# A change to a kernel

A Trainium2 kernel in raw Bass. Each change is traced through the code before it is run; then its result is given, and at the end why.

## The inputs

From the reference program:

~~~python
D_MODEL = 2048
BATCH = 1
SEQ = 256
DEPTH = 1
N_HEADS_ATTN = 8
HEAD_DIM = 128
N_IDX_HEADS = 16
IDX_DIM = 64
TOPK_MAX = 256
Q_BLOCK = 128
N_RET_HEADS = 8
RET_QK_DIM = 128
RET_V_DIM = 256
RET_CHUNK = 128
N_MEM = 256
N_MEM_HEADS = 4
MEM_HEAD_DIM = 256
D_FF = -(-8 * D_MODEL // (3 * 256)) * 256
ROPE_THETA = 10000.0
EPS = 1e-6
N_BRANCHES = 3
A_WIDTH = N_HEADS_ATTN * HEAD_DIM
IDX_Q_WIDTH = N_IDX_HEADS * IDX_DIM
RET_QK_WIDTH = N_RET_HEADS * RET_QK_DIM
RET_V_WIDTH = N_RET_HEADS * RET_V_DIM
MEM_WIDTH = N_MEM_HEADS * MEM_HEAD_DIM
COL_SIZES = (A_WIDTH, A_WIDTH, A_WIDTH, IDX_Q_WIDTH, IDX_DIM, N_IDX_HEADS,
             RET_QK_WIDTH, RET_QK_WIDTH, RET_V_WIDTH, RET_V_WIDTH, MEM_WIDTH, N_BRANCHES * D_MODEL)
COL_SPLITS = tuple(sum(COL_SIZES[:i + 1]) for i in range(len(COL_SIZES) - 1))
IN_COLS = sum(COL_SIZES)
DEPTH_2 = 2
N_A = DEPTH_2 // 2
N_B = DEPTH_2 - N_A
SSM_WIDTH = D_MODEL
SSM_GROUP = 16
SSM_GROUPS = SSM_WIDTH // SSM_GROUP
N_KV = 4
def setup_inputs(seed=0):
    out = dict(first_inputs(seed))
    for name, value in second_inputs(seed + 1).items():
        if name != "x":
            out[name + "_2"] = value
    return out
def setup_inputs(seed=0):
    import zlib
    import numpy as np
    out = dict(_drawn_inputs(seed))
    spreads = {}
    factors = {'g_mem': 6.442,
     'norm_g_2': 8.0,
     'mod_b_2': 8.0,
     'ssm_lam_re_2': 64.0,
     'ssm_lam_im_2': 3.712,
     'ssm_log_step_2': 4.01,
     'ssm_b_re_2': 5.117,
     'ssm_b_im_2': 4.981,
     'ssm_c_re_2': 5.218,
     'ssm_c_im_2': 5.082,
     'ssm_w_glu_2': 3.71,
     'ssm_b_glu_2': 8.0,
     'kv_norm_g_2': 8.0,
     'kv_mod_b_2': 8.0,
     'cmp_pe_2': 8.0,
     'cmp_w1_2': 2.725,
     'cmp_b1_2': 34.723,
     'cmp_b2_2': 64.0,
     'final_norm_g_2': 8.162}
    for name, (base, spread) in spreads.items():
        noise = np.random.default_rng([zlib.crc32(name.encode()), seed]).standard_normal(out[name].shape)
        drawn = base * np.exp(spread * noise) if base else spread * noise
        out[name] = __import__('jax').numpy.asarray(drawn.astype(out[name].dtype))
    for name, factor in factors.items():
        out[name] = (out[name] * factor).astype(out[name].dtype)
    return out
~~~

## The kernel

This version passes the check below. Parts that the changes do not touch are left out, as marked.

~~~python
from contextlib import ExitStack
import concourse.bass as bass
import numpy as np
from concourse import mybir
F32 = mybir.dt.float32
F32R = mybir.dt.float32r
I32 = mybir.dt.int32
ALU = mybir.AluOpType
ACT = mybir.ActivationFunctionType
AX = mybir.AxisListType.X
P = 128
S = 256
D = 2048
# ... lines 14 to 29 left out
RING, UNIT = 4, 2048
# ... lines 31 to 39 left out
PHASES = [
# ... lines 41 to 43 left out
    ("fo1", FF_PARTS[1], 8), ("su", 16, 8), ("sz", 16, 32), ("glu", 16, 8), ("so", 16, 8),
# ... lines 45 to 64 left out
    elif _with:
        _run += _list
        if _name == _with[0][0][-1]:
            ORDER += with_mods(_run, _with[0][1])
            _run = []
    else:
        ORDER += _list
    B0[_name], NB[_name] = BANKS, _banks
    BANKS += _banks
POS = {x: n for n, x in enumerate(ORDER)}
UNITS = len(ORDER)
STREAM_UNITS = -(-UNITS // RING) * RING
MIX_TURN = POS[("mod", MIX_PIECE + 1, 0)] - POS[("mod", MIX_PIECE, 0)]
MIX_BODY = ORDER[POS[("unit", "mix", 0)]:][:MIX_TURN]
def segment(phase):
    out = []
    for x in ORDER[POS[("unit", phase, 0)]:]:
        if x[0] == "unit" and x[1] != phase:
            break
        out += [x]
    return out
VECS = ["g_pre_mix", "g_mem", "g_pre_ffn", "norm0", "norm1", "kv_norm", "c", "b_glu", "d_skip"] + PIECES
V = {n: i for i, n in enumerate(VECS)}
SSM_CHUNKS, PAIRS = D // P, 4
SSM_BODY = 4
SSM_B, SSM_C = PAIRS * 2 * P, 2 * P
SSM_COLS = SSM_B + SSM_C
CONSTS_MADE = 6
LATE = 1533
SSM_AHEAD = 4
SSM_GELU0 = 1
TURN_F = 6.283185
MIX_GATES = (4, 10, 18, 24, 30, 38)
# ... lines 98 to 104 stand in the diff
def heads_in_turn(name, n, first=0):
    out = []
    for h in range(n + 2):
        out += [(name + "_logits", first + h)] * (h < n)
        out += [(name + "_turn", first + h - 1)] * (1 <= h <= n)
        out += [(name + "_values", first + h - 2)] * (h >= 2)
    return out
def spread(phase, tasks=()):
    out, done = [], 0
    units = segment(phase)
    n = sum(x[0] == "unit" for x in units)
    for step in units:
        out += [step]
        if step[0] == "unit":
            want = -(-len(tasks) * (step[2] + 1) // n)
            out += tasks[done:want]
            done = want
        elif step[2] == KT - 1:
            out += [("mod_turn", step[1], c) for c in range(4)]
    return out
def with_ropes(steps):
    out, due = [], []
    for s in steps:
        out += [s]
        if s[0] == "unit":
            out += due
            due = [("rope", s[1], s[2] // 2)] if s[2] % 2 or s[1] == "ik" else []
    return out + due
def mixer_steps():
    att = heads_in_turn("att", N_ATT)
    ret = [x for h in range(N_RET + 1) for x in [("ret_scores", h)] * (h < N_RET) + [("ret_values", h - 1)] * (h > 0)]
    idx = [("idx_w", 0)] + [("idx", h) for h in range(N_IDX)]
    topk = [("topk", t, r) for t in range(TT) for r in range(TOPK // 16)] + [("topk_end",)]
# ... lines 138 to 168 left out
BEFORE_S5_OUT = [("gate", "s5", j) for j in range(D // CHUNK)]
# ... lines 170 to 173 left out
for _steps in (MIXER, "mix", AFTER_MIX, OUT, BEFORE_FFN, *FFN_OUT, BEFORE_S5, "s5", BEFORE_S5_OUT, S5_OUT, NSA,
               BEFORE_NSA_OUT):
    if _steps == "s5":
        SSM_SIDE0 = _n
        _n += SSM_CHUNKS * PAIRS
# ... lines 179 to 201 left out
HI = []
# ... lines 203 to 222 left out
def program(nc, A, out, x_kept):
    with ExitStack() as ctx:
        def sb(name, shape):
            return ctx.enter_context(nc.sbuf_tensor(name, shape, F32))
# ... lines 227 to 234 left out
        def r32(ap):
            return bass.AP(tensor=fast[ap.tensor.name][:].tensor, offset=ap.offset, ap=ap.ap)
        def as32(ap):
            return r32(ap).bitcast(F32)
        ring = two_types("ring", [P, RING, UNIT])
        hi = two_types("hi", [P, RING, UNIT])
        arena = [two_types("arena_low", [P, ARENA[0] * 256]), two_types("arena_high", [P, ARENA[1] * 256])]
        work = sb("work", [P, 7, CHUNK])
        early = sb("early", [P, EARLY])
        perms = early[:, 0:2 * P].rearrange("p (k m) -> p k m", k=2)
        w_iw = early[:, 256:512].rearrange("p (k n) -> p k n", k=KT)
        ropes = early[:, 512:1536].rearrange("p (k t) -> p k t", k=4)
        selbias = early[:, 1536:2048].rearrange("p (t s) -> p t s", t=TT)
        ikT = early[:, 2048:2560].rearrange("p (h s) -> p h s", h=2)
        w_ng = early[:, 0:768].rearrange("p (k n) -> p k n", k=KT)
        cmp_w2 = early[:, 768:1024].rearrange("p (j n) -> p j n", j=2)
        b1_rows = early[:, 1024:1280].rearrange("p (j n) -> p j n", j=2)
        b2_row = early[:, 1280:1408]
        cmp_pe = early[:, 1408:1472].rearrange("p (j l) -> p j l", j=2)
        cmp_add = early[:, 1472:1502].rearrange("p (t n) -> p t n", t=TT)
        cmp_keep = early[:, 1502:1532].rearrange("p (t n) -> p t n", t=TT)
        b2_col = early[:, 1532:1533]
        hid = early[:, 1536:1656].rearrange("p (j n) -> p j n", j=2)
        kcT = early[:, 1656:1716]
        gates = early[:, 1720:1816].rearrange("p (t n) -> p t n", t=TT)
        v_tmp = early[:, 2048:2560].rearrange("p (g n) -> p g n", g=NKV)
        cst = sb("cst", [P, CST])
        ident = cst[:, 0:128]
        causal = cst[:, 128:640].rearrange("p (t s) -> p t s", t=TT)
        time_row = cst[:, 640:896]
        vecs = cst[:, 896:896 + len(VECS) * KT].rearrange("p (v c) -> p v c", c=KT)
        freq = cst[:, CST - 2:CST]
        ones = sb("ones", [P, P])
        modv = sb("modv", [P, len(PIECES), KT])
        gains = sb("gains", [P, 3, KT])
        c_act = sb("c_act", [P, KT])
        iw = sb("iw", [P, TT, N_IDX])
# ... lines 272 to 279 stand in the diff
            piece, at = (0, kb) if kb < ARENA[0] else (1, kb - ARENA[0])
            return arena[piece][:, at * 256:at * 256 + n]
        def tokens(kb, n=D):
            return area(kb, TT * n).rearrange("p (t n) -> p t n", t=TT)
        def feats(kb, n=KT):
            return area(kb, n * S).rearrange("p (c t) -> p c t", c=n)
        def pair(kb_hi, kb_lo, n=KT):
            return feats(kb_hi, n), feats(kb_lo, n)
        hT, memT, mem_in, x_in = pair(0, 16), pair(32, 48), tokens(64), tokens(80)
        mkT, mv, mqT, o_cT = feats(64, 8), tokens(72, 1024), feats(80, 8), pair(96, 104, 8)
        iqT, score, top = feats(32, 8), tokens(40, S), tokens(42, S)
        rqT, rkT, rv = feats(48, 8), feats(56, 8), tokens(64)
        decay = area(80, N_RET * S).rearrange("p (h t) -> p h t", h=N_RET)
        aqT, akT, av, o_aT = feats(32, 8), feats(40, 8), tokens(88, 1024), pair(48, 56, 8)
        o_bT, mixed, mixT = pair(32, 80), tokens(64), pair(0, 16)
        xr, y, xn, h2T = tokens(32), tokens(96), tokens(80), pair(0, 16)
        actT = pair(48, 48 + FF_PARTS[0], FF_PARTS[0])
        h3T, uT, zT = pair(0, 16), feats(48), pair(0, 64)
        cos_t, sin_t = [area(32, 1024), area(36, 1024)], [area(40, 1024), area(44, 1024)]
        ssm_in = area(96, 2 * SSM_COLS).rearrange("p (b n) -> p b n", b=2)
        ssm_c = area(106, 2 * 3 * P).rearrange("p (b k q c) -> p b k q c", b=2, k=3, q=PAIRS)
        ssm_tmp = area(109, 2 * P)
        yT = pair(80, 96)
        hkvT, hnT, cin = pair(0, 16), pair(64, 48), area(64, 4 * NKV * S).rearrange(
            "p (j h g t) -> p j h g t", j=2, h=2, g=NKV)
        ksT, kwT, vs, vw = feats(96, NKV), feats(100, NKV), tokens(104, 512), tokens(108, 512)
        qT, o_tok, oT = feats(0), tokens(16), pair(64, 48)
        zs = area(80, 2 * TT * CHUNK).rearrange("p (b t n) -> p b t n", b=2, t=TT)
        v_blocks = area(88, NKV * CHUNK).rearrange("p (g n) -> p g n", g=NKV)
        final_row, y_out = area(0, D), tokens(16)
        def halves(i):
            return work[:, i, :].rearrange("p (t s) -> p t s", t=2)
        prob, probT = (0, 1), (2, 3)
# ... lines 313 to 317 left out
        row, nsa_row, frac_t, abs_t = early[:, 0:D], area(80, D), early[:, 0:1024], early[:, 1024:2048]
# ... lines 319 to 329 left out
        ssm_buf = [ssm_bufs[3 * q:3 * q + 3] for q in range(PAIRS)]
        whole_t = cos_t
# ... lines 332 to 341 left out
        side_done = sem("side_done")
# ... lines 343 to 356 left out
        ssm_cmul, ssm_turns, ssm_whole, ssm_frac, ssm_trig = (
# ... lines 358 to 388 left out
        NORM_TO = {"mem": (memT, vecs[:, V["g_mem"], :], None), "x": (hT, vecs[:, V["g_pre_mix"], :], None),
                   "x1": (h2T, vecs[:, V["g_pre_ffn"], :], None),
                   "x2": (h3T, gains[:, 0, :], modv[:, PIECES.index("s5_shift"), :]),
                   "x3": (hkvT, gains[:, 1, :], modv[:, PIECES.index("kv_shift"), :])}
        S_MAG, S_TURN, S_KRE, S_KIM, S_NKIM = 0, 1, 2, 3, 4
        block = ctx.enter_context(nc.Block())
        @block.sync
        def _(sp):
# ... lines 397 to 400 left out
            with sp.Fori(1, STREAM_UNITS // RING) as turn:
                for s in range(2 * RING):
                    sp.wait_ge(units_done, turn * (2 * RING) + (s + 1 - 2 * RING))
                    sp.wait_ge(cut_done, turn * (2 * RING) + (s + 1 - 2 * RING))
                    sp.dma_start(halves_of_ring[:, s, :], A["stream"][bass.ds(turn * (2 * RING) + s, 1)]
# ... lines 406 to 411 left out
        def _(pe):
            def cut_half(phase, u, h, i=None, per=0):
                g = POS[("unit", phase, u)]
                value = 2 * g + h + 1
                pe.wait_ge(cut_done, value if i is None else i * (2 * per) + value)
# ... lines 417 to 427 left out
            def t_unit(phase, u, x, i=None, per=0, uses=0, own_bank=None):
                b, half = (B0[phase] + u // 2, (u % 2) * S) if own_bank is None else (own_bank, 0)
                for h in range(2):
                    slot = cut_half(phase, u, h, i, per)
                    if h == 0:
                        bank = free_bank(b, i, uses) if half == 0 else stream_bank(b)
                    for k in range(h * KT // 2, (h + 1) * KT // 2):
                        cols = slice(k * P, (k + 1) * P)
                        for n, (w, part) in enumerate(((hi, 0), (hi, 1), (ring, 0))):
                            mm = pe.matmul(bank[:, half:half + S], r32(w[:, slot, cols]), r32(x[part][:, k, :]),
                                           start=(k == 0 and n == 0), stop=(k == KT - 1 and n == 2))
                    release(mm, phase, u, h)
# ... lines 440 to 460 left out
            T_RHS = {"mk": memT, "mq": hT, "ik": hT, "iq": hT, "aq": hT, "ak": hT, "rq": hT, "rk": hT,
                     "su": h3T, "sz": h3T, "glu": yT, "kvt": hkvT, "nq": hnT}
# ... lines 463 to 476 left out
            def plain_unit(phase, u):
                if phase in T_RHS:
                    t_unit(phase, u, T_RHS[phase])
# ... lines 480 to 496 left out
            def side(step):
# ... lines 498 to 602 left out
                elif kind in ("turn_y", "turn_mix", "turn_o"):
                    src, done, value = {"turn_y": (rv, ret_gated, 8), "turn_mix": (mixed, mix_done, 1),
                                        "turn_o": (o_tok, o_added, O_ADDS)}[kind]
                    if step[1] == 0:
                        pe.wait_ge(done, value)
# ... lines 608 to 704 left out
            for part, tiles in enumerate(FF_PARTS):
                ff = f"ff{part}"
                for w in first[ff] if part == 0 else []:
                    pe.wait_ge(*w)
                with pe.Fori(0, tiles // 4) as i:
                    for u in range(8):
                        t_unit(ff, u, h2T, i, 8, 1)
                steps(FFN_OUT[part])
            steps(BEFORE_S5)
            for w in last_banks("su"):
                pe.wait_ge(*w)
            def inputs(cc, q, i):
                n, buf = SSM_SIDE0 + cc * PAIRS + q, cc % 2
                pe.wait_ge(ssm_prod, i * n_pairs + (cc * PAIRS + q + 1))
                if q == 0:
                    pe.wait_ge(ssm_landed[buf], i * 32 + 16 * (cc // 2 + 1))
                for part in range(2):
                    at = (2 * q + part) * P
                    mm = pe.matmul(side_bank(n)[:, part * S:(part + 1) * S], ssm_in[:, buf, at:at + P],
                                   uT[:, bass.ds(i * SSM_BODY + cc, 1), :].rearrange("p a t -> p (a t)"),
                                   start=True, stop=True)
                mm.then_inc(side_done, 1)
            def outputs(cc, q, bank, i):
                pe.wait_ge(ssm_back, i * n_pairs + (cc * PAIRS + q + 1))
                back = ssm_buf[q][1:]
                for m, (k, turned, part) in enumerate(((0, 0, 0), (1, 1, 1), (2, 1, 0), (2, 0, 1))):
                    mm = pe.matmul(bank[32 * q:32 * q + 32, 0:S], ssm_c[:, cc % 2, k, q, :],
                                   back[turned][:, part * S:(part + 1) * S], start=(m == 0), stop=(m == 3))
                mm.then_inc(ssm_y, 1)
            n_pairs = SSM_BODY * PAIRS
            for n in range(SSM_SIDE0 - 4, SSM_SIDE0):
                pe.wait_ge(*read(n))
            pe.nop().then_inc(ssm_y, SSM_AHEAD)
            with pe.Fori(0, SSM_CHUNKS // SSM_BODY) as i:
                for q in range(PAIRS):
# ... lines 740 to 748 stand in the diff
                            inputs(cc + 1, q, i)
            steps([("unit", "glu", u) for u in range(16)] + BEFORE_S5_OUT + S5_OUT)
            pe.wait_ge(late_landed, 16)
            steps(NSA)
            steps(BEFORE_NSA_OUT + [("unit", "no", u) for u in range(16)])
        @block.scalar
        def _(act):
            did = Steps(act, act_steps)
            act.dma_start(mem_in, A["mem"].rearrange("(t p) n -> p t n", p=P)).then_inc(mem_landed, 16)
            act.dma_start(cst[:, :], A["cst"]).then_inc(consts_landed, 16)
            act.dma_start(early[:, 0:512], A["early"]).then_inc(consts_landed, 16)
            act.dma_start(x_in, A["x"].rearrange("(t p) n -> p t n", p=P)).then_inc(x_landed, 16)
            act.dma_start(pos_i, A["positions"].broadcast_to([P, S])).then_inc(pos_landed, 16)
            act.dma_start(s5_raw, A["s5_raw"]).then_inc(s5_raw_landed, 16)
            def root(n_norm):
                act.wait_ge(norm_mean, n_norm + 1)
                act.activation(stat[:, 2:4], stat[:, 2:4], ACT.Sqrt).then_inc(norm_root, 1)
            def squares(src, n_norm, junk):
                for t in range(TT):
                    if t:
                        did.wait()
                    did(act.activation(junk, src[:, t, :], ACT.Square, accum_out=stat[:, t:t + 1]))
                did.wait()
                act.nop().then_inc(norm_squares, 1)
                root(n_norm)
            def local(step):
                if step[0] == "rms":
                    act.wait_ge(x_landed, 16)
                    act.wait_ge(norm_scaled, TT)
                    squares(x_in, 1, tokens(0)[:, 1, :])
                elif step[0] == "angles":
                    for which in range(2):
# ... lines 781 to 784 left out
                        act.activation(ropes[:, 2 * which, :], rope_abs, ACT.Sin, scale=-1.0,
                                       bias=half_pi[:, 0:1]).then_inc(rope_ready, 1)
# ... lines 787 to 801 left out
            T_DST = {"mk": mkT, "mq": mqT, "su": uT, "sz": zT[1], "nq": qT}
            N_DST = {"mv": mv, "av": av, "rv": rv}
            def cut(g, i=None, per=0):
                if g >= UNITS or ORDER[g][0] == "mod" or ORDER[g][1] == "cw":
                    return
                for h in range(2):
                    value = 16 * (g // RING + 1)
                    act.wait_ge(landed[(2 * g + h) % (2 * RING)], value if i is None else i * (per // RING * 16) + value)
                    if g >= RING:
                        value = 2 * (g - RING) + h + 1
                        act.wait_ge(units_done, value if i is None else i * (2 * per) + value)
# ... lines 813 to 829 left out
            def unit(phase, u):
                if phase in T_DST and u % 2:
                    act.wait_ge(*multiplied(phase, u))
                    copy_bank(phase, u // 2, both(T_DST[phase], u // 2), ACT.Silu if phase == "sz" else ACT.Copy)
# ... lines 834 to 887 left out
            def side(step):
# ... lines 889 to 946 left out
                elif kind == "gate":
                    act.wait_ge(*written(n))
                    to = row if step[1] == "s5" else nsa_row
# ... lines 950 to 990 left out
                    m = MIX_GATES.index(step[2] + 1)
                    b = B0["mix"] + 4 * m
                    act.wait_ge(units_done, i * (2 * MIX_TURN) + (2 * POS[step] + 2))
                    for t in range(TT):
                        old = b + t + 2 - 8
                        act.wait_ge(evacuated[old % 4], i * 6 + (old // 4 + 1))
                        act.activation(work[:, (m % 2) * 2 + t, :], stream_bank(b + t),
                                       ACT.Sigmoid).then_inc(evacuated[(b + t) % 4], 1)
            steps(AFTER_MIX)
            act.dma_start(xr, A["x"].rearrange("(t p) n -> p t n", p=P)).then_inc(x_again_landed, 16)
            act.dma_start(row, A["g_post_mix"].broadcast_to([P, D])).then_inc(rows_landed, 16)
            steps(OUT)
            branch_root(0)
            act.wait_ge(res_added, TT)
            squares(xr, NORMS["x1"], xn[:, 0, :])
            act.dma_start(row, A["g_post_ffn"].broadcast_to([P, D])).then_inc(rows_landed, 16)
            steps(BEFORE_FFN)
            for part, tiles in enumerate(FF_PARTS):
                ff = f"ff{part}"
                with act.Fori(0, tiles // 4) as i:
                    for u in range(8):
                        g = POS[("unit", ff, u)]
                        cut(g + LEAD, i, 8)
                        if u % 2:
                            act.wait_ge(units_done, i * 16 + (2 * g + 2))
                            act.activation(work[:, u // 2, 0:S], stream_bank(B0[ff] + u // 2)[:, 0:S],
                                           ACT.Silu).then_inc(ff_gate, 1)
                steps(FFN_OUT[part])
            did.wait()
            act.nop().then_inc(res_squares, 1)
            branch_root(1)
            act.wait_ge(res_added, 2 * TT)
# ... lines 1023 to 1033 stand in the diff
                did.wait()
# ... lines 1035 to 1040 stand in the diff
                did.enter(i, 3 * SSM_BODY)
                def gelu(cc):
                    b = B0["sz"] + 2 * cc + 1
                    act.wait_ge(evacuated[b % 4], i * 2 + (b // 4 + 1))
                    act.activation(uT[:, bass.ds(i * SSM_BODY + cc, 1), :].rearrange("p a t -> p (a t)"),
                                   work[:, TMP[cc % 2], 0:S], ACT.Gelu_apprx_tanh).then_inc(ssm_gelu, 1)
                for cc in range(SSM_BODY):
                    buf = (cc + 1) % 2
# ... lines 1049 to 1054 stand in the diff
                    act.activation(zT[1][:, bass.ds(i * SSM_BODY + cc, 1), :].rearrange("p a t -> p (a t)"),
                                   stream_bank(b)[:, 0:S], ACT.Silu).then_inc(evacuated[b % 4], 1)
                    if cc:
                        gelu(cc - 1)
                    tables(i * SSM_BODY + (cc + 2), buf)
                    cut(g + LEAD, i, SSM_BODY)
                gelu(SSM_BODY - 1)
                did.leave(SSM_CHUNKS // SSM_BODY)
# ... lines 1063 to 1068 stand in the diff
            steps([("unit", "glu", u) for u in range(16)] + BEFORE_S5_OUT + S5_OUT)
            act.wait_ge(res_added, 3 * TT)
            squares(xr, NORMS["x3"], xn[:, 0, :])
            act.dma_start(early[:, 0:LATE], A["late"]).then_inc(late_landed, 16)
            steps(NSA)
            steps(BEFORE_NSA_OUT + [("unit", "no", u) for u in range(16)])
            act.dma_start(final_row, A["final_norm_g"].broadcast_to([P, D])).then_inc(final_row_landed, 16)
            act.wait_ge(res_added, 4 * TT)
            squares(xr, NORMS["out"], xn[:, 0, :])
        @block.vector
        def _(dve):
            did = Steps(dve, dve_steps)
            def then(ins):
                did(ins)
                did.wait()
            def rms(n_norm, src, dst):
                dve.wait_ge(norm_squares, n_norm + 1)
                dve.tensor_scalar(stat[:, 2:4], stat[:, 0:2], 1.0 / D, EPS, ALU.mult, ALU.add).then_inc(norm_mean, 1)
                dve.wait_ge(norm_root, n_norm + 1)
                then(dve.reciprocal(stat[:, 4:6], stat[:, 2:4]))
                for t in range(TT):
                    dve.tensor_scalar(dst[:, t, :], src[:, t, :], stat[:, 4 + t:5 + t], None,
                                      ALU.mult).then_inc(norm_scaled, 1)
            def angles():
                dve.wait_ge(pos_landed, 16)
                then(dve.tensor_copy(rope_pos, pos_i))
                for w in range(2):
                    r, k = rope_ang[w], rope_k
                    then(dve.tensor_scalar(r, rope_pos, freq[:, w:w + 1], None, ALU.mult))
                    then(dve.tensor_scalar(k, r, 1.0 / TURN, ROUND, ALU.mult, ALU.add))
                    then(dve.tensor_scalar(k, k, -ROUND, None, ALU.add))
                    then(dve.scalar_tensor_tensor(out=r, in0=k, scalar=-TURN_HI, in1=r, op0=ALU.mult, op1=ALU.add))
                    then(dve.scalar_tensor_tensor(out=r, in0=k, scalar=-TURN_LO, in1=r, op0=ALU.mult, op1=ALU.add))
                    dve.tensor_scalar(r, r, -PI, PI, ALU.max, ALU.min).then_inc(ang_ready, 1)
                    dve.wait_ge(ang_ready, w + 1)
            def s5_states():
                lr, li, dt, w_, e_, a_, b_, c_ = (s5_raw[:, 0, :], s5_raw[:, 1, :], s5_dt, s5_tmp[0], s5_tmp[1], s5_tmp[2],
                                                 s5_tmp[3], s5_tmp[4])
                mag, turn, kre, kim, nkim = (s5[:, r, 0:SSM_CHUNKS * PAIRS] for r in range(5))
# ... lines 1108 to 1124 left out
                then(dve.tensor_scalar(turn, a_, 1.0 / TURN, None, ALU.mult))
# ... lines 1126 to 1141 left out
                then(dve.tensor_tensor(c_, c_, w_, ALU.subtract))
# ... lines 1143 to 1145 left out
            def softmax_tail(a, n, p, masked):
# ... lines 1147 to 1152 left out
                dve.tensor_tensor(p, p, stat[:, at + 6:at + 8].unsqueeze(2).broadcast_to([P, TT, S]),
# ... lines 1154 to 1186 left out
            def side(step):
                kind, n = step[0], SIDE[step]
                done = side_read[n % 4]
                if kind == "norm":
# ... lines 1191 to 1193 left out
                    for c in range(2):
                        k = 2 * j + c
                        part, hi_k, lo_k = side_bank(n)[:, c * S:(c + 1) * S], dst[0][:, k, :], dst[1][:, k, :]
                        if shift is None:
                            ins = dve.scalar_tensor_tensor(out=r32(lo_k), in0=part, scalar=gain[:, k:k + 1], in1=as32(hi_k),
                                                           op0=ALU.mult, op1=ALU.subtract)
                        else:
                            then(dve.tensor_scalar(lo_k, part, gain[:, k:k + 1], shift[:, k:k + 1], ALU.mult, ALU.add))
                            ins = dve.tensor_tensor(r32(lo_k), lo_k, as32(hi_k), ALU.subtract)
                    ins.then_inc(done, 1)
                elif kind in ("mem_values", "att_values", "turn_y", "turn_mix", "turn_o"):
# ... lines 1205 to 1207 left out
                    if kind == "att_values":
                        dve.tensor_tensor(r32(dst[1][:, j, :]), side_bank(n)[:, 0:S], as32(dst[0][:, j, :]),
                                          ALU.subtract).then_inc(done, 1)
                    else:
                        dve.tensor_tensor(r32(both(dst[1], j)), side_bank(n), as32(both(dst[0], j)), ALU.subtract).then_inc(done, 1)
                elif kind == "mod_turn":
                    mod_vec(step[1], step[2], n)
                elif kind == "rope":
# ... lines 1216 to 1221 left out
                    cos, sin = (ropes[:, 2 * w + k, :].unsqueeze(1).broadcast_to([P, heads, S]) for k in range(2))
# ... lines 1223 to 1281 left out
                elif kind == "ret_values":
# ... lines 1283 to 1293 left out
                    if h == N_RET - 1:
# ... lines 1295 to 1299 left out
                        for hh in range(N_RET):
                            for t in range(TT):
                                k = TT * hh + t
                                yh = rv[:, t, hh * RETV:(hh + 1) * RETV]
                                did(dve.tensor_scalar(yh, yh, ret_stat[:, k, 0:1], stat[:, 48 + k:49 + k],
                                                      ALU.subtract, ALU.mult))
# ... lines 1306 to 1321 left out
                elif kind == "cmp_out" and step[1] == 1:
                    dve.wait_ge(*written(n))
                    dve.tensor_tensor(v_tmp[0:N_CMP, :, :],
                                      side_bank(n)[0:N_CMP, :].rearrange("p (g d) -> p g d", g=NKV),
                                      b2_row[0:N_CMP, :].unsqueeze(1).broadcast_to([N_CMP, NKV, P]),
# ... lines 1327 to 1332 left out
                    for q in range(4):
                        dve.wait_ge(hn_hi, q + 1)
                        whole, top_part = (x[:, 4 * q:4 * q + 4, :] for x in (hnT[1], hnT[0]))
                        dve.tensor_tensor(r32(whole), whole, as32(top_part), ALU.subtract).then_inc(hn_cut, 1)
                elif kind == "cmp_logits":
# ... lines 1338 to 1340 left out
                    add, keep = (m.unsqueeze(2).broadcast_to([P, TT, HPG, N_CMP]) for m in (cmp_add, cmp_keep))
                    logit4 = side_bank(n)[:, 0:2 * P].rearrange("p (t h n) -> p t h n", t=TT, h=HPG)[:, :, :, 0:N_CMP]
                    st = stat[:, 8:16]
                    def row_of(x):
                        return x.unsqueeze(2).broadcast_to([P, TT * HPG, N_CMP])
# ... lines 1346 to 1351 left out
                    dve.tensor_tensor(p3, p3, row_of(st), ALU.subtract).then_inc(head_max, 1)
# ... lines 1353 to 1357 left out
                elif kind in ("cmp_values", "sel_values", "win_values"):
# ... lines 1359 to 1369 left out
                    if br == 0:
                        t = step[2]
                        head = gates[:, t, HPG * g:HPG * (g + 1)].unsqueeze(2).broadcast_to([P, HPG, P])
# ... lines 1373 to 1378 left out
                    else:
                        h = step[1]
                        part = work[:, TMP[1], 0:2 * P].rearrange("p (t d) -> p t d", t=TT)
                        gate = gates[:, :, br * NQ + h:br * NQ + h + 1].broadcast_to([P, TT, P])
# ... lines 1383 to 1388 left out
            def unit(phase, u):
                if phase == "kvt" and u % 2 and u < 8:
# ... lines 1391 to 1393 left out
                    for half in range(2):
                        pe_ = cmp_pe[:, j, half * CMP_STRIDE:(half + 1) * CMP_STRIDE]
                        ins = dve.tensor_tensor(
                            cin[:, j, half, g0:g0 + 2, :].rearrange("p g (n r) -> p (g n) r", r=CMP_STRIDE),
                            stream_bank(b).rearrange("p (m r) -> p m r", r=CMP_STRIDE),
                            pe_.unsqueeze(1).broadcast_to([P, 2 * S // CMP_STRIDE, CMP_STRIDE]), ALU.add)
# ... lines 1400 to 1414 left out
                elif phase == "glu" and u % 2:
# ... lines 1416 to 1422 left out
                    dve.tensor_tensor(r32(whole), whole, as32(top_part), ALU.subtract).then_inc(evacuated[(B0["glu"] + b) % 4], 1)
                elif phase in ("so", "no") and u % 4 == 3:
                    add_gated(2 if phase == "so" else 3, phase, u // 4)
            def cut(g, i=None, per=0, per_hi=0):
# ... lines 1427 to 1432 left out
                for h in range(2):
                    cols = slice(h * HALF, (h + 1) * HALF)
                    slot = ring[:, g % RING, cols]
                    if ORDER[g][0] == "unit":
                        value = 2 * HI[g] - 1 + h
                        dve.wait_ge(hi_made, value if i is None else i * (2 * per_hi) + value)
                        dve.tensor_tensor(r32(slot), slot, as32(hi[:, g % RING, cols]), ALU.subtract).then_inc(cut_done, 1)
# ... lines 1440 to 1442 left out
                    value = 16 * (g // RING + 1)
                    dve.wait_ge(landed[(2 * g + h) % (2 * RING)], value if i is None else i * (per // RING * 16) + value)
# ... lines 1445 to 1457 left out
            def mod_vec(piece, c, n, i=None):
# ... lines 1459 to 1462 left out
                else:
                    dve.wait_ge(side_done, i * 4 + (n + 1))
                    dst = modv[:, bass.ds(i + piece, 1), k].rearrange("p a k -> p (a k)")
                    bias = vecs[:, bass.ds(i + V[PIECES[piece]], 1), k].rearrange("p a k -> p (a k)")
# ... lines 1467 to 1490 left out
            def add_gated(n, phase, c):
                tag = "s5" if phase == "so" else "nsa"
# ... lines 1493 to 1522 left out
            with dve.Fori(0, MIX_LOOPS) as i:
                for step in MIX_BODY:
# ... lines 1525 to 1531 left out
                    for t in range(TT):
                        dst = mixed[:, t, bass.ds((i * 2 + c) * CHUNK, CHUNK)]
# ... lines 1534 to 1554 left out
            for part, tiles in enumerate(FF_PARTS):
                ff = f"ff{part}"
                with dve.Fori(0, tiles // 4) as i:
                    for u in range(8):
# ... lines 1559 to 1564 left out
                        top_part, low_part = (x[:, bass.ds(i * 4 + k, 1), :].rearrange("p a t -> p (a t)") for x in actT)
# ... lines 1566 to 1572 left out
                        dve.tensor_tensor(r32(low_part), whole, as32(top_part), ALU.subtract).then_inc(act_cut, 1)
# ... lines 1574 to 1586 left out
            n_pairs = SSM_BODY * PAIRS
            dve.nop().then_inc(ssm_prod, SSM_AHEAD)
            with dve.Fori(0, SSM_CHUNKS // SSM_BODY) as i:
                did.enter(i, n_pairs * 2)
                def table(t, cc, q):
                    return t[cc % 2][:, q * S:(q + 1) * S].unsqueeze(1).broadcast_to([P, 2, S])
                def products(cc, q):
                    p = cc * PAIRS + q
                    bank = flat2(side_bank(SSM_SIDE0 + p))
                    dve.wait_ge(side_done, i * n_pairs + (SSM_SIDE0 + p + 1))
                    dve.wait_ge(ssm_y, i * n_pairs + (p + 1))
                    did(dve.tensor_tensor(flat2(ssm_buf[q][0]), bank, table(cos_t, cc, q), ALU.mult))
                    dve.tensor_tensor(flat2(ssm_buf[q][1]), bank, table(sin_t, cc, q), ALU.mult).then_inc(ssm_prod, 1)
                def scans(cc, q):
                    p = cc * PAIRS + q
                    dve.wait_ge(ssm_rot, i * n_pairs + (p + 1))
                    col = s5[:, S_MAG, bass.ds(i * n_pairs + p, 1)]
                    for part in range(2):
                        z = ssm_buf[q][0][:, part * S:(part + 1) * S]
                        ins = dve.tensor_tensor_scan(z, col.broadcast_to([P, S]), z, 0.0, ALU.mult, ALU.add)
                    ins.then_inc(ssm_state, 1)
                def back(cc, q):
                    p = cc * PAIRS + q
                    dve.wait_ge(ssm_state, i * n_pairs + (p + 1))
# ... lines 1611 to 1613 left out
                def skip(cc):
                    b = B0["sz"] + 2 * cc + 1
                    dve.wait_ge(ssm_y, i * n_pairs + (PAIRS * (cc + 1) + SSM_AHEAD))
                    dve.wait_ge(ssm_gelu, i * SSM_BODY + max(cc - 1 + SSM_GELU0, 1))
                    d_col = vecs[:, V["d_skip"], bass.ds(i * SSM_BODY + cc, 1)]
                    dve.scalar_tensor_tensor(out=work[:, TMP[cc % 2], 0:S],
                                             in0=uT[:, bass.ds(i * SSM_BODY + cc, 1), :].rearrange("p a t -> p (a t)"),
                                             scalar=d_col, in1=stream_bank(b)[:, 0:S], op0=ALU.mult,
                                             op1=ALU.add).then_inc(evacuated[b % 4], 1)
                for cc in range(SSM_BODY):
                    dve.wait_ge(ssm_trig, i * SSM_BODY + (cc + 1))
# ... lines 1625 to 1628 left out
                    for q in range(PAIRS):
                        scans(cc, q)
                        if q + 2 < PAIRS:
                            products(cc, q + 2)
                        back(cc, q)
                    cut(POS[("unit", "sz", cc)] + LEAD, i, SSM_BODY, SSM_BODY)
                skip(SSM_BODY - 1)
                did.leave(SSM_CHUNKS // SSM_BODY)
            dve.wait_ge(ssm_back, SSM_CHUNKS * PAIRS)
            for b in range(4):
                dve.nop().then_inc(side_read[b], SSM_CHUNKS)
            for q in range(4):
                dve.wait_ge(y_hi, q + 1)
                dve.tensor_tensor(r32(yT[1][:, 4 * q:4 * q + 4, :]), uT[:, 4 * q:4 * q + 4, :], as32(yT[0][:, 4 * q:4 * q + 4, :]),
                                  ALU.subtract).then_inc(y_cut, 1)
            steps([("unit", "glu", u) for u in range(16)] + BEFORE_S5_OUT + S5_OUT)
            rms(NORMS["x3"], xr, xn)
            dve.wait_ge(late_landed, 16)
            steps(NSA)
            steps(BEFORE_NSA_OUT + [("unit", "no", u) for u in range(16)])
            n_norm = NORMS["out"]
            dve.wait_ge(norm_squares, n_norm + 1)
            dve.tensor_scalar(stat[:, 2:4], stat[:, 0:2], 1.0 / D, EPS, ALU.mult, ALU.add).then_inc(norm_mean, 1)
            dve.wait_ge(norm_root, n_norm + 1)
            then(dve.reciprocal(stat[:, 4:6], stat[:, 2:4]))
            dve.wait_ge(final_row_landed, 16)
            for t in range(TT):
                dve.scalar_tensor_tensor(out=y_out[:, t, :], in0=xr[:, t, :], scalar=stat[:, 4 + t:5 + t], in1=final_row,
                                         op0=ALU.mult, op1=ALU.mult).then_inc(out_ready, 1)
        @block.gpsimd
        def _(pool):
            did = Steps(pool, pool_steps)
            pool.memset(ones[:, :], 1.0).then_inc(consts_made, 1)
            pool.memset(half_pi[:, :], float(np.pi / 2)).then_inc(consts_made, 1)
            pool.memset(round_up[:, :], ROUND).then_inc(consts_made, 1)
            pool.memset(round_back[:, :], -ROUND).then_inc(consts_made, 1)
            pool.memset(ikT, 0.0).then_inc(consts_made, 1)
            pool.memset(s5[:, :, :], 0.0).then_inc(consts_made, 1)
            f4 = frac_t.rearrange("p (q t) -> p q t", q=PAIRS)
            times = time_row.unsqueeze(1).broadcast_to([P, PAIRS, S])
            pool.wait_ge(s5_params, 1)
            for w in last_banks("su"):
                pool.wait_ge(*w)
            pool.tensor_tensor(f4, times, s5[:, S_TURN, 0:PAIRS].unsqueeze(2).broadcast_to([P, PAIRS, S]),
# ... lines 1673 to 1678 stand in the diff
                for cc in range(SSM_BODY):
                    buf = cc % 2
                    c_re, c_im = (ssm_in[:, buf, SSM_B + k * P:SSM_B + (k + 1) * P].rearrange("p (q c) -> p q c", q=PAIRS)
                                  for k in range(2))
                    f_re, f_im, f_neg = (s5[:, r, bass.ds(i * n_pairs + cc * PAIRS, PAIRS)].unsqueeze(2)
                                         .broadcast_to([P, PAIRS, 32]) for r in (S_KRE, S_KIM, S_NKIM))
                    k0, k1, k2 = (ssm_c[:, buf, k, :, :] for k in range(3))
                    t0, t1 = (ssm_tmp[:, k * P:(k + 1) * P].rearrange("p (q c) -> p q c", q=PAIRS) for k in range(2))
                    for q in range(PAIRS):
                        p = cc * PAIRS + q
                        one, two = ssm_buf[q][0:2]
                        pool.wait_ge(ssm_prod, i * n_pairs + (p + 1 + SSM_AHEAD))
                        did(pool.tensor_tensor(one[:, 0:S], one[:, 0:S], two[:, S:2 * S], ALU.add))
                        pool.tensor_tensor(one[:, S:2 * S], one[:, S:2 * S], two[:, 0:S], ALU.subtract).then_inc(ssm_rot, 1)
                        if q == 0:
                            pool.wait_ge(ssm_landed[buf], i * 32 + 16 * (cc // 2 + 1))
                            did(pool.tensor_tensor(t0, c_re, f_re, ALU.mult))
                            did(pool.tensor_tensor(t1, c_im, f_im, ALU.mult))
                            did.wait()
                            did(pool.tensor_tensor(k0, t0, t1, ALU.subtract))
                            did(pool.tensor_tensor(k1, t1, t0, ALU.subtract))
                            did.wait()
                            did(pool.tensor_tensor(t0, c_re, f_neg, ALU.mult))
                            did(pool.tensor_tensor(t1, c_im, f_re, ALU.mult))
                            did.wait()
# ... lines 1704 to 1716 stand in the diff
def t_units(w):
    k, n = w.shape
    return w.reshape(k // P, P, n // P, P).transpose(2, 1, 0, 3).reshape(n // P, P, -1)
def n_units(w):
    k, n = w.shape
    return w.reshape(k // (KG * P), KG, P, n // CHUNK, CHUNK).transpose(3, 0, 2, 1, 4).reshape(-1, P, UNIT)
def kernel(**inputs):
    import concourse.bacc as bacc
    from concourse.bass_utils import run_bass_kernel_spmd
    x = {n: np.asarray(a) for n, a in inputs.items()}
    f = np.float32
    w = x["w_in"][0]
    cols, at = {}, 0
    for name, n in (("aq", 1024), ("ak", 1024), ("av", 1024), ("iq", 1024), ("ik", 64), ("iw", 16), ("rq", 1024),
                    ("rk", 1024), ("rv", 2048), ("rg", 2048), ("mq", 1024), ("ga", D), ("gb", D), ("gc", D)):
        cols[name] = w[:, at:at + n]
        at += n
    mem_kv, kv = x["w_mem_kv"][0], x["w_kv_2"]
    qg = x["nsa_w_qg_2"][0]
    s_in = x["ssm_w_in_2"][0]
    ff = x["w_ffn_in"][0]
    mix = [n_units(cols["ga"]).reshape(4, 4, P, UNIT), n_units(x["w_branch_a"][0]).reshape(4, 2, P, UNIT),
           n_units(cols["gb"]).reshape(4, 4, P, UNIT), n_units(x["w_branch_b"][0]).reshape(4, 4, P, UNIT),
           n_units(cols["gc"]).reshape(4, 4, P, UNIT), n_units(x["w_branch_c"][0]).reshape(4, 2, P, UNIT)]
    gate_up = np.stack([t_units(ff[:, :FF_T * P]), t_units(ff[:, FF_T * P:])], 1).reshape(2 * FF_T, P, UNIT)
    kv_cols = kv.reshape(D, 6, NKV * HD)
    cw = x["cmp_w1_2"].reshape(2, 2, CMP_STRIDE, HD, HD).transpose(0, 1, 3, 2, 4).reshape(4, P, UNIT)
    z = qg[:, NQ * HD + 3 * NQ:].reshape(D, 3, NKV, HPG * HD).transpose(0, 2, 1, 3).reshape(D, 3 * NQ * HD)
    mod_w, kvm = x["mod_w_2"], x["kv_mod_w_2"]
    m = [a.reshape(KT, P, D) for a in (mod_w[0][:, D:2 * D], mod_w[0][:, :D], mod_w[0][:, 2 * D:], kvm[:, :D], kvm[:, D:],
                                       mod_w[1][:, :D], mod_w[1][:, D:2 * D], mod_w[1][:, 2 * D:])]
    fo = x["w_ffn_out"][0]
    split = FF_PARTS[0]
    phases = {
# ... lines 1751 to 1756 left out
        "su": t_units(s_in[:, :D]), "sz": t_units(s_in[:, D:]), "glu": t_units(x["ssm_w_glu_2"][0]),
# ... lines 1758 to 1765 left out
    biases = [mod_b[0][D:2 * D], mod_b[0][:D], mod_b[0][2 * D:], kvb[:D], kvb[D:], mod_b[1][:D], mod_b[1][D:2 * D],
# ... lines 1767 to 1769 left out
    vec_rows = [x["g_pre_mix"][0], x["g_mem"][0], x["g_pre_ffn"][0], x["norm_g_2"][0], x["norm_g_2"][1],
                x["kv_norm_g_2"], x["c_2"][0], x["ssm_b_glu_2"][0], x["ssm_d_2"][0], *biases]
# ... lines 1772 to 1787 left out
    cst = np.concatenate([np.eye(P, dtype=f), causal.reshape(P, -1), np.broadcast_to(pos.astype(f), (P, S)),
# ... lines 1789 to 1793 left out
    late = np.concatenate([
        w_ng, x["cmp_w2_2"].transpose(1, 0, 2).reshape(P, -1), b1.reshape(P, -1),
        np.broadcast_to(x["cmp_b2_2"][1], (P, HD)), x["cmp_pe_2"].transpose(2, 0, 1).reshape(P, -1),
# ... lines 1797 to 1801 left out
    bc = np.zeros((SSM_CHUNKS + 1, P, SSM_COLS), f)
    bmat = bc[:SSM_CHUNKS, :, :SSM_B].reshape(SSM_CHUNKS, PAIRS, 2, 16, PAIRS, 2, 2, 64)
    cmat = np.zeros((SSM_CHUNKS, 2, 64, 2, PAIRS, 2, 16), f)
    for part, name in enumerate(("ssm_b_re_2", "ssm_b_im_2")):
        b = x[name][0].reshape(SSM_CHUNKS, PAIRS, 2, 64, 16)
        for q in range(PAIRS):
            for g in range(2):
                bmat[:, q, g, :, q, part, g, :] = b[:, q, g].transpose(0, 2, 1)
    bc[:SSM_CHUNKS, :, :SSM_B] = bmat.reshape(SSM_CHUNKS, P, SSM_B)
    for part, name in enumerate(("ssm_c_re_2", "ssm_c_im_2")):
        c = x[name][0].reshape(SSM_CHUNKS, PAIRS, 2, 16, 64)
        for g in range(2):
            cmat[:, g, :, part, :, g, :] = c[:, :, g].transpose(0, 3, 1, 2)
    bc[:SSM_CHUNKS, :, SSM_B:] = cmat.reshape(SSM_CHUNKS, P, SSM_C)
# ... lines 1816 to 1829 left out
~~~

## The check

Each version is built for the chip and then run in the instruction-level simulator with its race detector on. The run must end, and the outputs must be finite and agree with the reference within bounds. A version can fail by a data race, a semaphore race, a deadlock, NaN or inf, wrong values, a read of memory that it has not written, or a refusal by the build. The simulator fills memory that was never written with NaN and refuses most reads of bytes that still belong to an earlier tile.

## Change 1, to the kernel above

~~~diff
--- before.py
+++ after.py
@@ -98,7 +98,7 @@
 MIX_ENDS = (6, 14, 20, 26, 34, 40)
 CMP_PAD = 32
 RETV = 256
-S5_PAIRS = (SSM_CHUNKS + 1) * PAIRS
+S5_PAIRS = (SSM_CHUNKS + 2) * PAIRS
 EARLY, CST = 2560, 898 + len(VECS) * KT
 ARENA = 48, 64
 O_ADDS = NKV * TT + 2 * NQ
@@ -272,8 +272,8 @@
         stat = sb("stat", [P, 64])
         bn = sb("bn", [P, TT, 6])
         s5 = sb("s5", [P, 5, S5_PAIRS])
-        half_pi = sb("half_pi", [P, 1])
-        round_up, round_back = sb("round_up", [P, 1]), sb("round_back", [P, 1])
+        biases = sb("biases", [P, 3])
+        half_pi, round_up, round_back = biases[:, 0:1], biases[:, 1:2], biases[:, 2:3]
         bn_all = sb("bn_all", [P, TT * N_RET, 2])
         psum = ctx.enter_context(nc.psum_tensor("psum", [P, 8, CHUNK], F32))
         def area(kb, n):
@@ -740,9 +740,9 @@
                     inputs(0, q, i)
                 for cc in range(SSM_BODY):
                     b = B0["sz"] + 2 * cc
+                    t_unit("sz", cc, h3T, i, SSM_BODY, 2, b)
                     bank = free_bank(b + 1, i, 2)
                     pe.wait_ge(ssm_cmul, i * SSM_BODY + cc + 1)
-                    t_unit("sz", cc, h3T, i, SSM_BODY, 2, b)
                     for q in range(PAIRS):
                         outputs(cc, q, bank, i)
                         if cc + 1 < SSM_BODY:
@@ -1023,11 +1023,12 @@
             squares(xr, NORMS["x2"], xn[:, 0, :])
             act.dma_start(x_kept.rearrange("(t p) n -> p t n", p=P), xr).then_inc(x_stored, 16)
             steps(BEFORE_S5)
-            def tables(value, buf):
+            def wholes(value, buf):
                 act.wait_ge(ssm_turns, value)
                 did(act.activation(whole_t[buf], frac_t, ACT.Identity, bias=round_up[:, 0:1]))
                 did.wait()
                 act.activation(whole_t[buf], whole_t[buf], ACT.Identity, bias=round_back[:, 0:1]).then_inc(ssm_whole, 1)
+            def tables(value, buf):
                 act.wait_ge(ssm_frac, value)
                 did(act.activation(abs_t, frac_t, ACT.Abs))
                 did(act.activation(sin_t[buf], frac_t, ACT.Sin, scale=TURN_F))
@@ -1035,6 +1036,7 @@
                 act.activation(cos_t[buf], abs_t, ACT.Sin, scale=-TURN_F, bias=half_pi[:, 0:1]).then_inc(ssm_trig, 1)
             act.dma_start(ssm_in[:, 0, :], A["ssm_bc"][0]).then_inc(ssm_landed[0], 16)
             act.wait_ge(x_stored, 16)
+            wholes(1, 0)
             tables(1, 0)
             act.nop().then_inc(ssm_gelu, SSM_GELU0)
             with act.Fori(0, SSM_CHUNKS // SSM_BODY) as i:
@@ -1049,6 +1051,7 @@
                     act.wait_ge(ssm_y, i * (SSM_BODY * PAIRS) + PAIRS * cc + SSM_AHEAD)
                     act.dma_start(ssm_in[:, buf, :], A["ssm_bc"][bass.ds(i * SSM_BODY + (cc + 1), 1)]
                                   .rearrange("a p n -> p (a n)")).then_inc(ssm_landed[buf], 16)
+                    wholes(i * SSM_BODY + (cc + 2), buf)
                     g = POS[("unit", "sz", cc)]
                     b = B0["sz"] + 2 * cc
                     act.wait_ge(units_done, i * (2 * SSM_BODY) + (2 * g + 2))
@@ -1063,6 +1066,7 @@
             act.wait_ge(ssm_landed[0], 16 * (SSM_CHUNKS // 2 + 1))
             act.wait_ge(ssm_gelu, SSM_CHUNKS + SSM_GELU0)
             act.wait_ge(ssm_trig, SSM_CHUNKS + 1)
+            act.wait_ge(ssm_turns, SSM_CHUNKS + 2)
             act.dma_start(xr, x_kept.rearrange("(t p) n -> p t n", p=P)).then_inc(x_again_landed, 16)
             for q in range(4):
                 act.activation(r32(yT[0][:, 4 * q:4 * q + 4, :]), uT[:, 4 * q:4 * q + 4, :], ACT.Copy).then_inc(y_hi, 1)
@@ -1673,6 +1677,9 @@
                                ALU.mult).then_inc(ssm_turns, 1)
             pool.wait_ge(ssm_whole, 1)
             pool.tensor_tensor(frac_t, frac_t, whole_t[0], ALU.subtract).then_inc(ssm_frac, 1)
+            pool.wait_ge(ssm_trig, 1)
+            pool.tensor_tensor(f4, times, s5[:, S_TURN, PAIRS:2 * PAIRS].unsqueeze(2).broadcast_to([P, PAIRS, S]),
+                               ALU.mult).then_inc(ssm_turns, 1)
             n_pairs = SSM_BODY * PAIRS
             with pool.Fori(0, SSM_CHUNKS // SSM_BODY) as i:
                 did.enter(i, SSM_BODY * (6 + PAIRS))
@@ -1704,13 +1711,13 @@
                             pool.tensor_tensor(k2, t0, t1, ALU.subtract).then_inc(ssm_cmul, 1)
                             pool.wait_ge(ssm_cmul, i * SSM_BODY + (cc + 1))
                         if q == 1:
-                            turn = s5[:, S_TURN, bass.ds(i * n_pairs + (cc + 1) * PAIRS, PAIRS)]
-                            pool.wait_ge(ssm_trig, i * SSM_BODY + (cc + 1))
+                            pool.wait_ge(ssm_whole, i * SSM_BODY + (cc + 2))
+                            pool.tensor_tensor(frac_t, frac_t, whole_t[(cc + 1) % 2], ALU.subtract).then_inc(ssm_frac, 1)
+                        if q == PAIRS - 1:
+                            turn = s5[:, S_TURN, bass.ds(i * n_pairs + (cc + 2) * PAIRS, PAIRS)]
+                            pool.wait_ge(ssm_trig, i * SSM_BODY + (cc + 2))
                             pool.tensor_tensor(f4, times, turn.unsqueeze(2).broadcast_to([P, PAIRS, S]),
                                                ALU.mult).then_inc(ssm_turns, 1)
-                        if q == 2:
-                            pool.wait_ge(ssm_whole, i * SSM_BODY + (cc + 2))
-                            pool.tensor_tensor(frac_t, frac_t, whole_t[(cc + 1) % 2], ALU.subtract).then_inc(ssm_frac, 1)
                 did.leave(SSM_CHUNKS // SSM_BODY)
             pool.wait_ge(*written(SIDE[("cmp_hidden", 1)]))
             pool.memset(v_blocks, 0.0).then_inc(v_zero, 1)
~~~

### Trace

1. Hunks in diff order.
- `S5_PAIRS` goes from 17·4 = 68 to 18·4 = 72, so `s5` is [P, 5, 72].
- `half_pi`, `round_up` and `round_back` become columns of one `biases` [P, 3].
- PE: `t_unit("sz", ...)` moves above `free_bank(b + 1, i, 2)` and the `ssm_cmul` wait.
- ACT: `tables` splits into `wholes` (`ssm_turns` → `ssm_whole`) and `tables` (`ssm_frac` → `ssm_trig`). The prologue calls both.
- ACT loop: `wholes(4i+cc+2, buf)` runs right after the `ssm_in` DMA, while `tables` keeps its place after `gelu`.
- ACT end: a wait `ssm_turns >= 18` is added.
- Pool prologue: wait `ssm_trig >= 1`, then the turn product for chunk 1.
- Pool loop: the subtraction moves to q = 1. The turn product moves to q = 3, for chunk cc+2.

2. `s5` indices. The last turn product has i = 3, cc = 3: start 48 + 5·4 = 68, end 72, the exact width. Columns 64 to 71 are not among those `s5_states` slices (`0:SSM_CHUNKS * PAIRS` = 64). `pool.memset(s5[:, :, :], 0.0)` covers all 72, so these are written zeros.

3. Space, in bytes per partition from the printed allocations: ring 32768, hi 32768, arena 114688, work 14336, early 10240, together 204800. `cst` is 898 + 17·16 = 1170 floats (eight pieces), 4680. Then ones 512, modv 512, gains 192, c_act 64, iw 128, stat 256, bn 48, s5 1440, biases 12, bn_all 128. The total is 212772, or 212832 with rounding to 32. The usable figure of about 208 KiB in the Trainium skill's SBUF page is 212992. With 32-byte rounding s5 grows by 64 and the merged constants give back 64. Without rounding the net is +80.

4. `biases` columns. `half_pi[:, :]` now slices an access pattern, as the code already does with `cos_t[buf]` and `ssm_in`. The three memsets write separate 4-byte columns and `CONSTS_MADE` stays 6. ACT takes each as a [P, 1] bias at a 4-byte offset, which is legal.

5. PE move. Does `t_unit` need anything that the two later waits gave? It reads `ring` and `hi` behind `cut_half`, reads `h3T`, and writes bank b behind its own `free_bank(b, ...)`. `ssm_cmul` guards `ssm_c`, read only in `outputs`. `free_bank(b + 1)` guards the bank that `outputs` writes. Both waits still precede `outputs`, and b and b+1 are different banks. An earlier `units_done` lets ACT write `zT[1]` (arena 64 to 80) sooner; h3T 0–32, tables 32–48, uT 48–64 and `ssm_in`, `ssm_c` and `ssm_tmp` from 96 are all elsewhere.

6. Semaphore counts by hand.
- Pool prologue: turns = 1, waits whole 1, frac = 1, waits trig 1, turns = 2.
- ACT prologue: `wholes(1, 0)`, `tables(1, 0)`, trig = 1.
- i = 0, cc = 0: ACT `wholes(2, 1)` finds turns 2 and gives whole 2. Pool q = 1 waits whole 2, reads `whole_t[1]`, frac = 2. ACT `tables(2, 1)` gives trig 2. Pool q = 3 waits trig 2 and gives turns 3.
- i = 1, cc = 2: ACT needs turns 8, given by pool at cc = 1, q = 3 (4+1+3). Buffer index (2+1)%2 = 1 is the same on both engines.
- i = 3, cc = 3: whole 17, frac 17, trig 17, turns 18. The final ACT waits of trig 17 and turns 18 match, so no increment is missing.

7. `frac_t` hazards. Could the turn product overwrite values ACT still reads? Abs and Sin read `frac_t`; `did.wait()` comes before the cosine that raises `ssm_trig`, and Pool waits for that value. Pool's subtraction reads its own product only after `ssm_whole`, itself raised after ACT saw `ssm_turns`. That is a semaphore chain, so the GPSIMD page's warning that consecutive Pool instructions are no barrier between cores is met. `abs_t` is rewritten only after frac n+1, which lies behind trig n.

8. `whole_t` is `cos_t`, and this is the write that moved earlier. The old call stood after `gelu(cc - 1)`, hence after DVE's `skip(cc - 1)`. Now `wholes` writes `cos_t[(cc+1)%2]`, last read by DVE for chunk cc−1, without that wait. Is it still ordered? The retained wait is `ssm_y >= 16i + 4cc + 4`; with `SSM_AHEAD` = 4 from the nop, this means every `outputs` of chunk cc−1 has finished. Each waits for `ssm_back` of its pair, and `products` for those pairs lies before that through `ssm_prod`, `ssm_rot` and `ssm_state`. The body of `back` is partly left out, but PE reads both of its results behind the same `ssm_back`. At cc = 0 of a later turn the value 16i + 4 covers chunk 3 of the turn before. The cosine's overwrite of the whole numbers waits for `ssm_frac`, so Pool has finished reading.

9. First use of `cos_t[1]`. It lies in the old `xr` (32 to 48). `act.wait_ge(x_stored, 16)` precedes it, and the norm reads of `xr` fed `h3T`, which the "su" units have consumed.

10. Cycles. Pool q = 3 of cc now waits for trig cc+2, which needs ACT's silu, `gelu(cc - 1)` and frac cc+2. Frac came at Pool q = 1. The silu needs PE's sz unit cc, which follows `outputs(cc - 1)` and `inputs(cc)`; these need earlier rotations and other earlier work. The gelu needs DVE `skip(cc - 1)`, which needs the outputs of cc−1. The lines placing that skip are left out, but its printed waits do not depend on later Pool work. Pool's rotation for q = 3 is issued before the trig wait, so DVE's last scan and its `cut` can finish. Pool q = 1 waits for whole cc+2, which needs turns cc+2 (Pool, previous chunk) and `ssm_y` of chunk cc−1. No wait leads back to itself.

11. `did` counts. ACT has one in `wholes` and two in `tables` per chunk, matching `did.enter(i, 3 * SSM_BODY)`. Pool has six plus four per chunk, matching `6 + PAIRS`; the moved operations use their own semaphores.

12. After the loop. Pool's extra product writes `early[:, 0:1024]`, which ACT's gate later uses as `row`. Trig 17 no longer covers that write, and the new `ssm_turns >= 18` does. Its values are never consumed.

13. Weighing. No fault follows from the printed lines. The riskiest new access is the earlier write of `whole_t[buf]` over a cosine table; the retained `ssm_y` wait, through `ssm_back`, closes it. The next riskiest is the trailing Pool write to `early`, closed by the new `ssm_turns` wait. The forecast is a pass, with some doubt left for the omitted lines.

Verdict before the run: it passes the check (chance of passing: 90 in 100).

### Result

The version passed the check.

## Why change 1 passed

A near version failed with a data race:

~~~text
RaceCondition: Single-core race (core 0)
WRITE(early) without proper synchronization with prior op WRITE(early) which is Pool instruction #286, but this WRITE is only synchronized with Pool instructions through #285.
Prior Instruction I-25265 :  PL TensorTensor out=[dt.float32@early_set:[[2560, 128], [1, 1024]]] in=[dt.float32@cst_set+640:[[1170, 128], [0, 4], [1, 256]], dt.float32@s5_set:R[Pool_tmp_25270][[360, 128], [1, 4], [0, 256]]] op=AluOpType.mult  update:S[ssm_turns]++1
[cut]
~~~

From that version to this one:

~~~diff
--- before.py
+++ after.py
@@ -1067,4 +1067,5 @@
             act.wait_ge(ssm_gelu, SSM_CHUNKS + SSM_GELU0)
             act.wait_ge(ssm_trig, SSM_CHUNKS + 1)
+            act.wait_ge(ssm_turns, SSM_CHUNKS + 2)
             act.dma_start(xr, x_kept.rearrange("(t p) n -> p t n", p=P)).then_inc(x_again_landed, 16)
             for q in range(4):
~~~

The change lets Pool run one turn product ahead: in the last trip, at `if q == PAIRS - 1:`, it writes `f4`, which is `frac_t` = `early[:, 0:1024]`, for a chunk that does not exist. No table is built from it, so `ssm_trig` stops at 17 and the old end wait `act.wait_ge(ssm_trig, SSM_CHUNKS + 1)` says nothing about that write. `early` is then reused: ACT's gate step takes `row`, which is `early[:, 0:D]`, and later `early[:, 0:LATE]` is loaded. The added `act.wait_ge(ssm_turns, SSM_CHUNKS + 2)` waits for the 18th increment (2 before the loop, 16 in it), carried by that very product.

The near version lacks only this line. Its message names as prior a Pool TensorTensor writing 1024 columns of `early`, with `s5` read at a register offset and `update:S[ssm_turns]++1`: the loop's product. It says the later write is synchronized only through Pool #285, one short of #286. The later write is cut from the message; likely it is the gate's write to `row`.

The rule comes from the message and the code: a write needs a wait that covers the last earlier write of the same bytes by another engine.

On a chip. No chip run of this version is shown, and a pass in the simulator leaves that open.

The trace in hindsight. The forecast was right, and step 12 decided it: "Trig 17 no longer covers that write, and the new `ssm_turns >= 18` does"; the near version's race confirms that. Step 6's counts (17, 17, 17, 18), step 2's end at 72 and step 3's total of 212772 bytes recount correctly. Step 13 ranked the `whole_t` write first and this one second; the near run shows this one needed its line. Steps 8 and 10 rested partly on left-out lines, the body of `back` and the place of `skip(cc - 1)`; the pass settles both doubts for the simulator only.

To carry over. When a producer in a loop is moved one trip ahead, find its extra last write and check that a wait that covers that write precedes the reuse of the buffer, since the consumer's final count no longer covers it.
